# A change to a kernel

A Trainium2 kernel in Tile. Each change is traced through the code before it is run; then its result is given, and at the end why.

## The inputs

From the reference program:

~~~python
D_MODEL = 1024
BATCH = 1
SEQ = 1024
DEPTH = 2
CHUNK = 64
Q_BLOCK = 128
NORM_EPS = 1e-6
SB_HEADS = 8
SB_HEAD_DIM = 64
SB_WIDTH = SB_HEADS * SB_HEAD_DIM
POOL_WINDOWS = (2, 4, 8, 16)
POOL_GROUPS = len(POOL_WINDOWS)
POOL_WIDTH = D_MODEL - SB_WIDTH
POOL_GROUP_DIM = POOL_WIDTH // POOL_GROUPS
EVEN_IN_WIDTH = 3 * SB_WIDTH + POOL_WIDTH
EVEN_MIX_WIDTH = SB_WIDTH + POOL_WIDTH
GLA_HEADS = 4
GLA_KEY_WIDTH = D_MODEL // 2
GLA_VALUE_WIDTH = D_MODEL
GLA_KEY_DIM = GLA_KEY_WIDTH // GLA_HEADS
GLA_VALUE_DIM = GLA_VALUE_WIDTH // GLA_HEADS
GLA_GATE_RANK = 16
GLA_TAU = 16.0
ODD_IN_WIDTH = 2 * GLA_KEY_WIDTH + 2 * GLA_VALUE_WIDTH + GLA_GATE_RANK
FFN_HIDDEN = 2816
CONV_WIDTH = 3
N_EVEN = (DEPTH + 1) // 2
N_ODD = DEPTH // 2
kernel_name = "hybrid_stickbreak_pool_gla_convffn"
_drawn_inputs = setup_inputs
def setup_inputs(seed: int = 0) -> dict:
    key = jax.random.key(seed)
    ks = jax.random.split(key, 20)
    f32 = jnp.float32
    def nrm(k, shape, scale):
        return jax.random.normal(k, shape, f32) * scale
    return {
        "x": nrm(ks[0], (BATCH, SEQ, D_MODEL), 1.0),
        "mix_norm_even": 1.0 + nrm(ks[1], (N_EVEN, D_MODEL), 0.02),
        "w_in_even": nrm(ks[2], (N_EVEN, D_MODEL, EVEN_IN_WIDTH), D_MODEL ** -0.5),
        "sb_q_gain": 1.0 + nrm(ks[3], (N_EVEN, SB_HEAD_DIM), 0.02),
        "sb_k_gain": 1.0 + nrm(ks[4], (N_EVEN, SB_HEAD_DIM), 0.02),
        "pool_w": nrm(ks[5], (N_EVEN, POOL_GROUPS, POOL_GROUP_DIM, POOL_GROUP_DIM), POOL_GROUP_DIM ** -0.5),
        "pool_scale": 1.0 + nrm(ks[6], (N_EVEN, POOL_WIDTH), 0.1),
        "w_out_even": nrm(ks[7], (N_EVEN, EVEN_MIX_WIDTH, D_MODEL), EVEN_MIX_WIDTH ** -0.5),
        "mix_norm_odd": 1.0 + nrm(ks[8], (N_ODD, D_MODEL), 0.02),
        "w_in_odd": nrm(ks[9], (N_ODD, D_MODEL, ODD_IN_WIDTH), D_MODEL ** -0.5),
        "gla_w_a2": nrm(ks[10], (N_ODD, GLA_GATE_RANK, GLA_KEY_WIDTH), GLA_GATE_RANK ** -0.5),
        "gla_b_a": nrm(ks[11], (N_ODD, GLA_KEY_WIDTH), 0.01),
        "gla_o_gain": 1.0 + nrm(ks[12], (N_ODD, GLA_VALUE_DIM), 0.02),
        "w_out_odd": nrm(ks[13], (N_ODD, GLA_VALUE_WIDTH, D_MODEL), GLA_VALUE_WIDTH ** -0.5),
        "ffn_norm": 1.0 + nrm(ks[14], (DEPTH, D_MODEL), 0.02),
        "ffn_w_up": nrm(ks[15], (DEPTH, D_MODEL, 2 * FFN_HIDDEN), D_MODEL ** -0.5),
        "ffn_conv_w": nrm(ks[16], (DEPTH, CONV_WIDTH, 2 * FFN_HIDDEN), CONV_WIDTH ** -0.5),
        "ffn_conv_b": nrm(ks[17], (DEPTH, 2 * FFN_HIDDEN), 0.01),
        "ffn_w_down": nrm(ks[18], (DEPTH, FFN_HIDDEN, D_MODEL), FFN_HIDDEN ** -0.5),
    }
def setup_inputs(seed=0):
    import zlib
    import numpy as np
    out = dict(_drawn_inputs(seed))
    spreads = {}
    factors = {'mix_norm_even': 2.816,
     'sb_q_gain': 8.0,
     'sb_k_gain': 8.0,
     'mix_norm_odd': 3.473,
     'gla_b_a': 22.145,
     'gla_o_gain': 21.871,
     'ffn_norm': 2.878,
     'ffn_conv_b': 6.012}
    for name, (base, spread) in spreads.items():
        noise = np.random.default_rng([zlib.crc32(name.encode()), seed]).standard_normal(out[name].shape)
        drawn = base * np.exp(spread * noise) if base else spread * noise
        out[name] = __import__('jax').numpy.asarray(drawn.astype(out[name].dtype))
    for name, factor in factors.items():
        out[name] = (out[name] * factor).astype(out[name].dtype)
    return out
~~~

## The kernel

This version passes the check below. Parts that the changes do not touch are left out, as marked.

~~~python
import itertools
from contextlib import ExitStack
from types import SimpleNamespace
import numpy as np
import concourse.bass as bass
import concourse.tile as tile
from concourse import mybir
from concourse.masks import make_identity
from concourse._compat import with_exitstack
F32 = mybir.dt.float32
R32 = mybir.dt.float32r
AF = mybir.ActivationFunctionType
ALU = mybir.AluOpType
P = 128
T = 1024
D = 1024
KT = D // P
NT = T // P
# ... lines 19 to 22 left out
NPAIR = HEADS // 2
POOLG = 4
HALO = 16
GH = 4
# ... lines 27 to 34 left out
C_MIXE = 0
C_FFN0 = 8
C_MIXO = 16
# ... lines 38 to 68 left out
):
    nc = tc.nc
    V, S, G, PE = nc.vector, nc.scalar, nc.gpsimd, nc.tensor
# ... lines 72 to 74 left out
    wpool = ctx.enter_context(tc.tile_pool(name="wpool", bufs=2))
    hpool = ctx.enter_context(tc.tile_pool(name="hpool", bufs=16))
    small = ctx.enter_context(tc.tile_pool(name="small", bufs=2))
    xpool = ctx.enter_context(tc.tile_pool(name="xpool", bufs=11))
    psum = ctx.enter_context(tc.tile_pool(name="psum", bufs=1, space=PSUM))
    dram = ctx.enter_context(tc.tile_pool(name="dram", bufs=1, space=bass.MemoryType.DRAM))
    def slot(dtype, name):
        return xpool.tile([P, T], dtype, tag="x", name=name)
    turns = {}
    def share_out(**uses):
        turns.clear()
        turns.update({u: itertools.cycle(b) for u, b in uses.items()})
    def bank(tag):
        return psum.tile([P, 512], F32, tag=f"bank{next(turns[tag])}", name=tag)
    share_out(lin=(0, 1), z=(2, 3), t=(4, 5), d=(6, 7))
    HALVES = [slice(0, 512), slice(512, 1024)]
    ORDER = [0, 4, 1, 5, 2, 6, 3, 7]
    def load_split(src, pool=None, tags=("whi", "wlo", "wraw"), eng=None, nb=2, raw=None, parts=None,
                   fetched=None):
        srcs = src if isinstance(src, list) else [src]
# ... lines 95 to 98 left out
        elif raw is None:
            raw = (pool if len(tags) > 2 else wpool).tile([P, n], F32, tag=tags[2] if len(tags) > 2 else "wraw",
                                                      name="wraw", bufs=2 if "draw" in tags else 1)
        hi = pool.tile([P, n], R32, tag=tags[0], name="whi", bufs=nb)
        lo = pool.tile([P, n], R32, tag=tags[1], name="wlo", bufs=nb)
        def fetch(cs):
            if not isinstance(src, list):
                nc.sync.dma_start(raw[:, cs], src[:, cs])
                return
            c = 0
            for a in src:
                to = raw[:, c:c + a.free_size()]
                nc.sync.dma_start(to if len(a.shape) == 2 else to.rearrange("p (m k) -> p m k", k=a.shape[2]), a)
                c += a.free_size()
        def part(cs):
            if fetched is None:
                fetch(cs)
            S.copy(hi[:, cs], raw[:, cs])
            (eng or V).tensor_tensor(lo[:, cs], raw[:, cs], hi[:, cs].bitcast(F32), op=ALU.subtract)
# ... lines 118 to 121 left out
        return hi, lo
    def mm3(out, w, a, first, last):
# ... lines 124 to 129 left out
        for i in range(n):
            PE.matmul(out[i], wl, ah[i], start=False, stop=last)
    def halves(t):
        return [t[:, cs] for cs in HALVES]
    def run(*gens):
        for g in gens:
            for _ in g:
                pass
    class Filler:
        def __init__(self):
            self.gens, self.debt = [], 0.0
        def add(self, *gens):
            self.gens += gens
        def fill(self, us):
            self.debt += us
            n = 0
            while n < len(self.gens) and self.debt > 0:
                try:
                    c = next(self.gens[n])
                except StopIteration:
                    self.gens.pop(n)
                    continue
                if c is None:
                    n += 1
                else:
                    self.debt -= c
            if not self.gens:
                self.debt = 0.0
        def drain(self, others=()):
            others = list(others)
            while self.gens:
                for c in self.gens.pop(0):
                    behind = [self.gens, others]
                    while c is None and any(behind):
                        q = behind[0] or behind[1]
                        try:
                            if next(q[0]) is not None:
                                break
                        except StopIteration:
                            pass
                        else:
                            if q is others:
                                break
                            behind[0] = []
                            continue
                        q.pop(0)
            self.gens, self.debt = [], 0.0
# ... lines 177 to 181 left out
    def linear(src, h, evac, tag, ks=None, eng=None, late=None):
        w = load_split(src, eng=eng) if not isinstance(src, tuple) else src
        ks = ks or list(range(KT))
# ... lines 185 to 195 left out
    def linear_h(src, h, evac, ks=None, eng=None, tag="lin"):
        w = load_split(src, eng=eng) if not isinstance(src, tuple) else src
        ks = ks or list(range(KT))
# ... lines 199 to 206 left out
    class Norm:
# ... lines 208 to 210 left out
        def add(self, x, parts=None):
            k = len(self.h)
            hi = hpool.tile([P, T], R32, tag="h", name="h_hi")
            lo = hpool.tile([P, T], R32, tag="h", name="h_lo")
            g = pcol(self.col + k)
            for cs in parts or [slice(0, T)]:
                S.activation(hi[:, cs], x[:, cs], AF.Copy, scale=g)
                V.scalar_tensor_tensor(lo[:, cs], x[:, cs], g, hi[:, cs].bitcast(F32), op0=ALU.mult,
                                       op1=ALU.subtract)
            self.h.append((hi, lo))
            if k == 0:
                self.acc = self.acc_tile()
                S.activation(self.acc, x, AF.Square)
                return
            sq = self.sq_tile()
            S.activation(sq, x, AF.Square)
            (self.add_eng or (V if k == KT - 1 else G)).tensor_tensor(self.acc, self.acc, sq, op=ALU.add)
        def stats(self, tag):
            st = bank(tag)
            for j in range(NT):
                PE.matmul(st[:, 2 * j:2 * j + 2], self.acc[:, j * P:(j + 1) * P], ones[:, 0:2],
                          start=True, stop=True, skip_group_check=True)
            rt = small.tile([P, NT], F32, tag="rt", name="rt")
            S.activation(rt, st[:, 0:2 * NT].rearrange("p (j c) -> p j c", c=2)[:, :, 0],
                         AF.Sqrt, scale=1.0 / D, bias=epsc)
            V.reciprocal(rstd_tok, rt)
            self.dg = self.sq_tile()
            V.tensor_tensor(self.dg.rearrange("p (j m) -> p j m", m=P),
                            ident.unsqueeze(1).to_broadcast([P, NT, P]),
                            rstd_tok.unsqueeze(2).to_broadcast([P, NT, P]), op=ALU.mult)
        def spread(self, tags):
            for cs in HALVES:
                bc = bank(next(tags))
                PE.matmul(bc, ones, self.dg[:, cs], start=True, stop=True)
                S.copy(rstd_bc[:, cs], bc)
    class NormBlocks(Norm):
        def __init__(self, layer, gain_col, acc_tile, sq_tile, by_dma=True):
            Norm.__init__(self, gain_col, acc_tile, sq_tile)
            self.layer, self.n, self.by_dma = layer, 0, by_dma
            self.b11, self.b12, self.b21, self.b22 = [], [], [], []
# ... lines 251 to 258 stand in the diff
            nc.sync.dma_start(xs[m], x)
            g = pcol(self.col + m)
            if m < KT // 2:
                self.b11.append(self.block(x[:, 0:512], g))
                self.b12.append(self.block(x[:, 512:T], g))
            else:
                self.b21.append(self.block(x[:, 0:512], g))
                self.b22.append(self.block(x[:, 512:T], g))
            self.n += 1
            sq = self.acc_tile() if self.n == 1 else self.sq_tile()
            S.activation(sq, x, AF.Square)
            if self.n == 1:
                self.part = self.acc = sq
            elif not self.by_dma:
                V.tensor_tensor(self.acc, self.acc, sq, op=ALU.add)
            elif self.n < KT - 1:
                G.dma_start(self.part, sq, accum_op=ALU.add)
            elif self.n == KT - 1:
                self.acc = sq
            else:
                V.tensor_tensor(self.acc, self.acc, sq, op=ALU.add)
                V.tensor_tensor(self.acc, self.acc, self.part, op=ALU.add)
            if m < KT // 2:
                S.activation(x, x, AF.Copy, scale=g)
# ... lines 283 to 288 left out
    G.memset(ones, 1.0)
    epsc = const.tile([P, 1], F32, name="epsc")
    G.memset(epsc, EPS)
    ind2 = const.tile([P, 2], F32, name="ind2")
    G.memset(ind2, 0.0)
    G.memset(ind2[0:64, 0:1], 1.0)
    G.memset(ind2[64:128, 1:2], 1.0)
    rstd_bc = const.tile([P, T], F32, name="rstd_bc")
    rstd_tok = const.tile([P, NT], F32, name="rstd_tok")
# ... lines 298 to 302 left out
    ep = ev.enter_context(tc.tile_pool(name="even", bufs=2, reuse_waits="tile"))
    def etile(tag, dtype=F32, n=T, bufs=2):
        return ep.tile([P, n], dtype, tag=tag, name=tag, bufs=bufs)
    tri = etile("pw", F32, 528)[:, 0:P]
    G.affine_select(out=tri, in_=ones, compare_op=ALU.is_ge, fill=0.0,
                    base=0, pattern=[[1, P]], channel_multiplier=-1)
    S.copy(later, tri)
    S.activation(nbig, ident, AF.Copy, scale=-MASK)
    norm = Norm(C_MIXE, lambda: slot(F32, "nacc"), lambda: etile("kl"), V)
    for k in range(KT):
        xt = slot(F32, "xt")
        if k == 0:
            pq, pk = [], []
            w_q0 = load_split(wqk[0], eng=G, parts=pq)
            w_k0 = load_split(wqk[NPAIR], eng=G, raw=etile("kg", F32, T, 1), parts=pk)
# ... lines 318 to 324 left out
        norm.add(xt, HALVES if k == 0 else None)
    nc.sync.dma_start(prm[:, C_CONV:], par[:, C_CONV:])
    nc.sync.dma_start(cntc, cnt)
    h = norm.h
    vt = [None] * NPAIR
    def values(half):
        wt = [load_split(wv[half, c], ep if half == 0 else None, ("ath", "atl") if half == 0 else ("whi", "wlo"))
              for c in range(2)]
        for pp in range(2):
            vt[2 * half + pp] = [slot(R32, "vt") for _ in range(2)]
        for j in range(NT):
            ps = bank("lin")[:, 0:256]
            for k in range(KT):
                wh, wl = wt[k // 4]
# ... lines 339 to 343 left out
                PE.matmul(ps, mm_l, wh[:, sl], start=False, stop=k == KT - 1)
                yield 0.325
            rs = rstd_tok[:, j:j + 1]
            for pp in range(2):
                dst = vt[2 * half + pp][j // 4].rearrange("p (j h t d) -> p j h t d", j=4, h=2, t=2)[:, j % 4]
                src = ps[:, pp * P:(pp + 1) * P].rearrange("p (h d) -> p h d", h=2)
                S.activation(dst[:, :, 0, :], src, AF.Copy, scale=rs)
                V.scalar_tensor_tensor(dst[:, :, 1, :], src, rs, dst[:, :, 0, :].bitcast(F32),
                                       op0=ALU.mult, op1=ALU.subtract)
# ... lines 353 to 356 left out
    def load(name, src, **kw):
        loaded[name] = load_split(src, **kw)
    def qk_prep(p, start=None, then=None):
        if start is not None:
            qg = slot(F32, "qg")
        else:
            pair = qd, kd = [[dram.tile([P, T], F32, tag=f"{n}{p}_{i}", name=n) for i in range(2)] for n in "qk"]
        sc = small.tile([P, 2, NT, 2], F32, tag="sc", name="sc")
# ... lines 365 to 368 left out
        def stats(i):
            st = bank("t" if start is None else "d")
            for j in range(NT):
# ... lines 372 to 374 left out
            rb = rstd_tok.unsqueeze(2).to_broadcast([P, NT, 2])
            V.tensor_tensor(sc[:, i], st[:, 0:16].rearrange("p (j c) -> p j c", c=2), rb, op=ALU.mult)
            V.tensor_tensor(sc[:, i], sc[:, i], rb, op=ALU.mult)
        def q_evac(cs, ps):
            g = pcol(C_QG)
            if start is not None:
                S.activation(qg[:, cs], ps, AF.Copy, scale=g)
# ... lines 382 to 384 left out
            S.activation(t[:, 0:512], ps, AF.Copy, scale=g)
            V.scalar_tensor_tensor(t[:, 512:T], ps, g, t[:, 0:512].bitcast(F32), op0=ALU.mult, op1=ALU.subtract)
            square(0, cs, ps)
            for i in range(2):
                nc.sync.dma_start(qd[i][:, cs], t[:, HALVES[i]].bitcast(F32))
        kg = etile("kg", F32, T, 1)
        def k_evac(cs, ps):
            S.activation(kg[:, cs], ps, AF.Copy, scale=pcol(C_KG))
# ... lines 393 to 398 left out
        else:
            yield from primed(linear_h(loaded.get(("q", p), wqk[p]), h, q_evac, eng=G),
                             lambda: load(("k", p), wqk[NPAIR + p], eng=G))
# ... lines 402 to 404 left out
            for _ in range(KT):
# ... lines 406 to 409 left out
            for _ in range(W2):
# ... lines 411 to 414 left out
        S.activation(sf, sf, AF.Sqrt, scale=1.0 / HD, bias=epsc)
        V.reciprocal(sf, sf)
        V.tensor_tensor(sc, sc, rstd_tok.unsqueeze(1).unsqueeze(3).to_broadcast([P, 2, NT, 2]), op=ALU.mult)
        qsc = small.tile([P, 2, NT * 2], F32, tag="qsc", name="qsc", bufs=3)
# ... lines 419 to 428 left out
        for _ in range(W3):
            yield None
        for i, cs in enumerate(HALVES):
# ... lines 432 to 434 left out
            V.tensor_tensor(kg[:, cs], kg[:, cs], bc, op=ALU.mult)
# ... lines 436 to 439 left out
        else:
            preps[p] = qd, kd, qsc
# ... lines 442 to 445 left out
            nc.sync.dma_start(kd[0], t.bitcast(F32))
            nc.sync.dma_start(kd[1], kg)
        yield None
    heads = {}
    def stack(p, a, parts=(slice(0, T),), eng=G):
# ... lines 451 to 459 left out
        for cs in parts:
            S.copy(kh[r, cs], kg[r, cs])
            S.copy(qs[r, cs], qg[r, cs])
            eng.tensor_tensor(kl[r, cs], kg[r, cs], kh[r, cs].bitcast(F32), op=ALU.subtract)
            eng.tensor_tensor(qs[o, cs], qg[r, cs], qs[r, cs].bitcast(F32), op=ALU.subtract)
            G.tensor_scalar(kh[o, cs], kh[r, cs].bitcast(F32), 1.0, 0.0, op0=ALU.mult, op1=ALU.add)
            G.tensor_scalar(kl[o, cs], kl[r, cs].bitcast(F32), 1.0, 0.0, op0=ALU.mult, op1=ALU.add)
# ... lines 467 to 472 left out
    def pool_in(g, then):
        ob = o_b[g] = slot(F32, "o_b")
        praw[g] = etile("praw", F32, P, 2)
        nc.sync.dma_start(praw[g], poolw[g])
        yield from primed(linear_h(loaded["x", g], h, lambda cs, ps: V.tensor_tensor(
            ob[:, cs], ps, rstd_bc[:, cs], op=ALU.mult)), then)
        w = 2 << g
        pooled = []
        for i in (1, 0):
# ... lines 482 to 484 left out
            for s in range(g + 1):
                d = 1 << s
                nx = etile("pw", F32, 528)
                if i == 0:
                    G.tensor_scalar(nx[:, 0:d], cur[:, 0:d], 1.0, 0.0, op0=ALU.mult, op1=ALU.add)
                    G.tensor_tensor(nx[:, d:n], cur[:, d:n], cur[:, 0:n - d], op=ALU.add)
                else:
                    G.tensor_tensor(nx[:, 2 * d:n], cur[:, 2 * d:n], cur[:, d:n - d], op=ALU.add)
                cur = nx
            if i == 0:
                G.tensor_tensor(cur[:, 0:16], cur[:, 0:16], cntc[:, g], op=ALU.mult)
            cs = HALVES[i]
            V.scalar_tensor_tensor(ob[:, cs], cur[:, n - 512:n], 1.0 / w, ob[:, cs],
                                   op0=ALU.mult, op1=ALU.subtract)
    def pool_out(g, late=False):
        ob = o_b[g]
        gh, gl = load_split(poolw[g], ep, ("gh", "gl"), nb=1, fetched=praw[g])
        if late:
            ph, pl = (hpool.tile([P, T], R32, tag="h", name=n) for n in ("ph", "pl"))
# ... lines 504 to 507 left out
        for _ in range(W4):
            yield None
        for cs in HALVES:
            po = bank("t")
            mm3([po], (gh, gl), ([ph[:, cs]], [pl[:, cs]]), True, True)
            S.activation(ob[:, cs], po, AF.Copy, scale=pcol(C_PS + g))
# ... lines 514 to 519 left out
    first, last = [5, 6, 0, 1, 2, 7], [4, 3]
    def out_w(m):
        return [woe[m][:, P:6 * P], wol[0][:, m * P:(m + 1) * P]]
    def split_h(k):
        if k - NPAIR in o_d:
            return load_split(o_d[k - NPAIR], hpool, ("h", "h"), nb=16, eng=G)
        src = o_a[k] if k < NPAIR else o_b[k - NPAIR]
# ... lines 527 to 610 left out
        S.activation(z, z, AF.Sigmoid, scale=qsc[:, 0, col:col + 1])
# ... lines 612 to 620 left out
    def transpose(u):
        tp = bank("t")
        nb = u.n // P
        for jj in range(nb):
            PE.transpose(tp[:, jj * P:(jj + 1) * P], u.bt[:, jj * P:(jj + 1) * P], ident)
        at = u.grp["at"]
# ... lines 627 to 634 left out
    def outputs(grp):
        p, a, g, at = grp["p"], grp["a"], grp["g"], grp["at"]
# ... lines 637 to 646 left out
        vl = small.tile([P, 256], F32, tag="ov", name="ov", bufs=1)
# ... lines 648 to 666 left out
    fl = Filler()
# ... lines 668 to 673 left out
    fl.drain()
# ... lines 675 to 700 left out
    for s in range(-LAG, N):
        rate = 0.0
        if s + LAG < N:
            u = units[s + LAG]
            if (u.p, u.a) != cur:
                if (u.p, u.a) != (3, 1):
                    todo = seg[u.p, u.a]
                    if cur is not None:
                        fl.drain([g for g, _ in todo])
# ... lines 710 to 721 left out
        done = pend
# ... lines 723 to 732 left out
    fl.drain()
# ... lines 734 to 738 left out
    norm = NormBlocks(0, C_FFN0, lambda: slot(F32, "nacc"), lambda: slot(F32, "nsq"))
    ws = [load_split([woe[:, :, 0:P].rearrange("m p k -> p m k")]), load_split(wol[1])]
# ... lines 741 to 751 left out
    def accumulate(ws, acts, tags, after=None):
# ... lines 753 to 756 left out
    def winograd(up, nm, wt, us, tm, t1=lambda: hpool.tile([P, T], R32, tag="h", name="blk")):
        T0, T1 = HALVES
        def ut(name, n=T, dtype=R32):
            return up.tile([P, n], dtype, name=name, tag=name)
        raw_g, s12, s34 = (ut(n, T, F32) for n in ("raw_g", "s12", "s34"))
# ... lines 762 to 766 left out
            raws[i] = wpool.tile([P, T], F32, tag="wraw", name="wraw", bufs=1)
# ... lines 768 to 771 left out
        def sums(i):
# ... lines 773 to 775 left out
            V.tensor_tensor(s34[:, T0], raws[i][:, T0], raw_g[:, T0], op=ALU.subtract)
        def split_a11(i, to=None):
            A[i] = to or [wpool.tile([P, T], R32, tag=n, name=n) for n in ("whi", "wlo")]
            split(*A[i], raws[i])
        def split(hi, lo, src):
            S.copy(hi, src)
            V.tensor_sub(lo, src, hi.bitcast(F32))
        def split_s12():
            split(s12h, s12l, s12)
        def split_s34():
            split(s34h, s34l, s34)
        def split_a22():
            split(a22[:, T0], a22[:, T1], raw_g[:, T1])
        def prod(a, rt, ps, first=True):
            for k in range(4):
                sl = slice(k * P, (k + 1) * P)
                (wh, wl), (ah, al) = (a[0][:, sl], a[1][:, sl]), (rt[k][:, T0], rt[k][:, T1])
# ... lines 793 to 796 left out
        S.activation(ngain, prm[:, nm.col + 4:nm.col + 8], AF.Copy, scale=-1.0)
        rhs = {n: [None] * 4 for n in ("T1", "T2", "T3", "T4")}
        def rblock(n, k):
            if n == "T4" and k < 3:
                t = slot(R32, "T4")
            elif n == "T1":
                t = t1()
            else:
                t = ut(f"{n}_{k}")
            src = {"T1": x[k][:, T0], "T3": x[k][:, T1], "T2": x[k + 4][:, T1], "T4": x[k + 4][:, T0]}[n]
            split(t[:, T0], t[:, T1], src)
            rhs[n][k] = t
        def rsums(k):
            lo_, hi_, g, ng = x[k], x[k + 4], pcol(nm.col + k + 4), ngain[:, k:k + 1]
            V.tensor_tensor(lo_[:, T0], lo_[:, T1], lo_[:, T0], op=ALU.subtract)
            V.scalar_tensor_tensor(lo_[:, T1], hi_[:, T1], g, lo_[:, T1], op0=ALU.mult, op1=ALU.subtract)
            V.scalar_tensor_tensor(hi_[:, T1], hi_[:, T1], ng, lo_[:, T0], op0=ALU.mult, op1=ALU.add)
            V.scalar_tensor_tensor(hi_[:, T0], hi_[:, T0], g, hi_[:, T1], op0=ALU.mult, op1=ALU.add)
        def scaled(dst, cs):
            V.tensor_tensor(dst, dst, rstd_bc[:, cs], op=ALU.mult)
        class Pair:
            def __init__(self, i):
                self.i = i
                tmp, self.ua, self.ug = tm[i % 2], us[2 * i % 3], us[(2 * i + 1) % 3]
                self.p1, self.u2, self.u3 = tmp[:, T0], tmp[:, T1], tmp[:, T0]
# ... lines 822 to 826 left out
            def P5(self):
                prod((s12h[:, T0], s12l[:, T0]), rhs["T1"], self.B)
            def P6(self):
                prod((s12h[:, T1], s12l[:, T1]), rhs["T2"], self.A, False)
                S.copy(self.u2, self.A)
            def P2(self):
                prod((self.ah[:, T1], self.al[:, T1]), nm.b21, self.C)
                V.tensor_tensor(self.ua[:, T0], self.p1, self.C, op=ALU.add)
            def P7(self):
                prod((s34h[:, T0], s34l[:, T0]), rhs["T3"], self.A, False)
                S.copy(self.u3, self.A)
                V.tensor_tensor(self.ug[:, T1], self.u3, self.B, op=ALU.add)
            def P4(self):
                prod((a22[:, T0], a22[:, T1]), rhs["T4"], self.D)
            def D21(self):
                V.tensor_tensor(self.ug[:, T0], self.u3, self.D, op=ALU.add)
            def P3(self):
                prod((s34h[:, T1], s34l[:, T1]), nm.b22, self.B, False)
                V.tensor_tensor(self.ua[:, T1], self.u2, self.B, op=ALU.add)
        return SimpleNamespace(**{n: v for n, v in locals().items() if n in WNAMES.split()})
    WNAMES = 'load_g load_a load_s4 sums split split_a11 split_a22 split_s12 split_s34 rblock rsums scaled Pair raw_g s12 s34 s12h s12l s34h s34l a22'
    def ffn(layer, nm, after, ow, mixt, onward=None):
        ev = ExitStack()
        up = ev.enter_context(tc.tile_pool(name=f"up{layer}", bufs=1, reuse_waits="tile"))
        T0, T1 = HALVES
        def raw_a(i):
            raw = wpool.tile([P, T], F32, tag="wraw", name="wraw", bufs=1)
            nc.sync.dma_start(raw, wup[layer, i])
            hi = wpool.tile([P, T], R32, tag="whi", name="whi")
            lo = wpool.tile([P, T], R32, tag="wlo", name="wlo")
            S.copy(hi, raw)
            V.tensor_sub(lo, raw, hi.bitcast(F32))
            return raw, hi, lo
# ... lines 860 to 863 left out
        rblock, rsums, scaled, Pair = w.rblock, w.rsums, w.scaled, w.Pair
        s12, s34, s12h, s12l, s34h, s34l = w.s12, w.s34, w.s12h, w.s12l, w.s34h, w.s34l
        loads = (load_g, load_a, load_s4)
        def conv(m, u, c):
            b = C_CONV + (layer * 2 * FT + m) * 4
            S.activation(c, u, AF.Identity, scale=pcol(b + 2), bias=pcol(b + 3))
            V.scalar_tensor_tensor(c[:, 1:], u[:, :T - 1], pcol(b + 1), c[:, 1:],
                                   op0=ALU.mult, op1=ALU.add)
            V.scalar_tensor_tensor(c[:, 2:], u[:, :T - 2], pcol(b), c[:, 2:],
                                   op0=ALU.mult, op1=ALU.add)
        AHEAD = 3
        first = []
        for i, hl, raw, tag in ((0, (s12h, s12l), s12, "lin"), (FT, (s34h, s34l), s34, "z")):
# ... lines 877 to 879 left out
        def plain_tile(w, ps, n):
# ... lines 881 to 883 left out
            mm3(ps, (w[0][:, sl], w[1][:, sl]), ([t[:, T0] for t in rt], [t[:, T1] for t in rt]),
                n == 0, n == KT - 1)
# ... lines 886 to 888 left out
        def plain(i, tags, amid=None):
            w, ps = raw_a(i)[1:], [bank(t) for t in tags]
            for n in range(KT):
# ... lines 892 to 896 left out
        add_tiles(ow, mixt, otags, ORDER[:AHEAD])
        for n, m in enumerate(ORDER):
            if n >= AHEAD:
                add_tiles(ow, mixt, otags, [m])
# ... lines 901 to 903 left out
        for k in range(4):
            rsums(k)
            for n in ("T4", "T2", "T3"):
                rblock(n, k)
        for n in range(KT - AHEAD, KT):
# ... lines 909 to 911 left out
        def evacuate(ps):
            us.append(slot(F32, "u"))
            for cs, b in zip(HALVES, ps):
                V.tensor_tensor(us[-1][:, cs], b, rstd_bc[:, cs], op=ALU.mult)
        for b in [b for _, b in first] + [ps]:
            evacuate(b)
        ps = plain(FT + 1, ("lin", "z"))
        for k in range(4):
            rblock("T1", k)
# ... lines 921 to 927 left out
        tm += [slot(F32, "tm") for _ in range(2)]
        cs_ = [slot(F32, "c") for _ in range(3)]
        acts = []
        down = []
        def first_down():
            for f, raw in ((0, s12), (1, s34)):
                w = load_split(wdn[layer, f])
                nc.sync.dma_start(raw, acts[f])
                t = [hpool.tile([P, T], R32, tag="h", name="act") for g in ("ahi", "alo")]
# ... lines 937 to 939 left out
        for i in range(FT):
# ... lines 941 to 944 left out
            elif i == 1:
                ua, ug = us[2], us[0]
                for cs, b in zip(HALVES, ps):
                    V.tensor_tensor(ug[:, cs], b, rstd_bc[:, cs], op=ALU.mult)
            else:
# ... lines 950 to 968 left out
                scaled(ug[:, T1], T1)
# ... lines 970 to 985 left out
                scaled(ua[:, T1], T1)
# ... lines 987 to 992 left out
            V.tensor_tensor(ca, ca, cg, op=ALU.mult)
            act = dram.tile([P, T], F32, tag=f"act{layer}_{i}", name="act")
            nc.sync.dma_start(act, ca)
            acts.append(act)
        for m in range(KT):
            x[m] = slot(F32, "x")
# ... lines 999 to 1004 left out
        for gi, n in enumerate(DGROUPS):
            last = gi == len(DGROUPS) - 1
            ws, hl = [], []
            for _ in range(n):
                if gi == 0:
                    w, t = down[f]
                else:
                    w = load_split(wdn[layer, f], dn, ("dhi", "dlo", "draw"), nb=6)
                    a32 = dn.tile([P, T], F32, tag="a32", name="a32")
                    nc.sync.dma_start(a32, acts[f])
                    if last:
                        t = [wpool.tile([P, T], R32, tag=g, name="act") for g in ("whi", "wlo")]
                    else:
                        t = [hpool.tile([P, T], R32, tag="h", name="act") for g in ("ahi", "alo")]
                    S.copy(t[0], a32)
                    G.tensor_tensor(t[1], a32, t[0].bitcast(F32), op=ALU.subtract)
                ws.append(w)
                hl.append(t)
                f += 1
            if last and onward is not None:
                then = onward(lambda src: load_split(src, dn, ("dhi", "dlo", "draw"), nb=6))
                accumulate(ws, hl, itertools.cycle(("z", "t", "d")),
                           lambda m: (after(m), next(then) if m >= 3 else None))
                for c in range(2):
                    raw = dn.tile([P, wov0.shape[2]], F32, tag="draw", name="draw", bufs=2)
                    ahead.append(load_split(wov0[c], raw=raw))
                run(then)
            else:
                accumulate(ws, hl, tags, after if last else None)
# ... lines 1034 to 1040 stand in the diff
    def blocks(k):
        return (norm.b11[k], norm.b12[k]) if k < 4 else (norm.b21[k - 4], norm.b22[k - 4])
    def linear_b(src, evac, tag, late=None):
        w = load_split(src) if not isinstance(src, tuple) else src
        ps = [bank(tag), bank(tag)]
        for k in range(KT):
            sl = slice(k * P, (k + 1) * P)
            rt = blocks(k)
            mm3(ps, (w[0][:, sl], w[1][:, sl]), ([t[:, T0] for t in rt], [t[:, T1] for t in rt]),
                k == 0, k == KT - 1)
            yield 1.3
        if late is not None:
            late.append(lambda: [evac(cs, p) for cs, p in zip(HALVES, ps)])
            return
        for cs, p in zip(HALVES, ps):
            evac(cs, p)
    def onward(load):
        return linear_b(load(wok[0]), lambda cs, ps: V.tensor_tensor(
            k0[0][:, cs], ps, rstd_bc[:, cs], op=ALU.mult), "lin", late=late)
    ffn(0, n0, lambda m: norm.add(m, x[m]), ws, [mix[k] for k in last], onward)
    def dt(name):
        return dram.tile([P, T], F32, tag=name, name=name)
    qd, kd, vhd, vld = ({(hd, a): dt(f"{n}{hd}_{a}") for hd in range(GH) for a in range(2)}
                        for n in ("qd", "kd", "vhd", "vld"))
    rd = {(hd, f): dt(f"rd{hd}_{f}") for hd in range(GH) for f in range(2)}
    ed = [dt(f"ed{hd}") for hd in range(GH)]
# ... lines 1067 to 1081 stand in the diff
            if jj == 0:
                vh, vl = to(a)
            ps = bank(next(tags))
            for k in range(KT):
                b = blocks(k)[a]
                hi, lo = b[:, jj * P:(jj + 1) * P], b[:, 512 + jj * P:512 + (jj + 1) * P]
                wh, wl = wt[k // 4]
                sl = slice((k % 4) * n, (k % 4 + 1) * n)
# ... lines 1090 to 1096 stand in the diff
            V.scalar_tensor_tensor(vl[:, fs], ps[:, 0:GDV], rs, vh[:, fs].bitcast(F32),
                                   op0=ALU.mult, op1=ALU.subtract)
            if hd == 0:
                S.activation(atok[:, j], ps[:, GDV:n], AF.Copy, scale=rs)
            if jj == 3:
# ... lines 1102 to 1109 stand in the diff
        alow, w2 = gin["a"], gin["w"] = slot(R32, "alow"), slot(R32, "w2s")
        w2s = gin["w"] = w2[:, 0:GH * GDK]
        zz, w2raw = w.raw_g, w.s34
        dma(w2raw[0:RANK, 0:GH * GDK], wa2)
        G.memset(zz, 0.0)
        S.copy(alow, zz)
        S.copy(w2s, zz[:, 0:GH * GDK])
        wr = w2raw[0:RANK, 0:GH * GDK]
        S.copy(w2s[0:RANK], wr)
        S.copy(w2s[32:32 + RANK], wr)
        V.tensor_sub(w2s[64:64 + RANK], wr, w2s[0:RANK].bitcast(F32))
        yield None
# ... lines 1122 to 1128 left out
    def gates(hds, tags, tiles):
        for hd, tag, (l1, l2) in zip(hds, tags, tiles):
            ba = pcol(C_BA + hd)
            for cs in HALVES:
                gp_ = bank(tag)
                PE.matmul(gp_, gin["w"][:, hd * GDK:(hd + 1) * GDK], gin["a"][:, cs], start=True, stop=True)
                S.activation(l1[:, cs], gp_, AF.Abs, bias=ba)
                V.tensor_scalar(l2[:, cs], gp_, ba, 0.0, op0=ALU.add, op1=ALU.min)
        for f in (AF.Sigmoid, AF.Ln):
            for l1, _ in tiles:
                S.activation(l1, l1, f)
        for hd, (l1, l2) in zip(hds, tiles):
            dec = decs[hd]
            lv = l1.rearrange("p (c t) -> p c t", t=64)
            mv = l2.rearrange("p (c t) -> p c t", t=64)
            V.tensor_tensor(dec, lv[:, :, 0], mv[:, :, 0], op=ALU.add)
            V.tensor_tensor(lv[:, :, 0:63], lv[:, :, 1:64], mv[:, :, 1:64], op=ALU.add)
            G.memset(lv[:, :, 63:64], 0.0)
            for c in range(NCH):
                rev = lv[:, c, ::-1]
                V.tensor_tensor_scan(rev, ones[:, 0:64], rev, 0.0, op0=ALU.mult, op1=ALU.add)
            V.tensor_tensor(dec, dec, lv[:, :, 0], op=ALU.add)
# ... lines 1151 to 1157 stand in the diff
        V.tensor_tensor(k32, k32, e, op=ALU.mult)
        yield
        for a in range(2):
            tp = bank("td"[a])
            for jj in range(4):
                j = 4 * a + jj
                PE.transpose(tp[:, jj * P:(jj + 1) * P], k32[:, j * P:(j + 1) * P], ident)
# ... lines 1165 to 1182 stand in the diff
    norm.stats("z")
    next(v)
    next(v)
# ... lines 1186 to 1196 stand in the diff
    dma(qraw, woq[0])
    next(v)
    w.split(*qw, qraw)
    run(v)
    g = gate_inputs()
    next(g)
    q32 = slot(F32, "q32")
    q = linear_b(tuple(qw), lambda cs, ps: V.tensor_tensor(q32[:, cs], ps, rstd_bc[:, cs], op=ALU.mult), "z")
    for _ in range(4):
        next(q)
    run(g)
    for _ in range(3):
        next(q)
# ... lines 1210 to 1216 stand in the diff
        for c, (hi, lo) in enumerate(to):
            raw = wpool.tile([P, T], F32, tag="wraw", name="wraw", bufs=1)
            dma(raw, wov[hd - 1][c])
            w.split(hi, lo, raw)
        return to
    FIRST, SECOND = range(4), range(4, NT)
    vtags = itertools.cycle("td")
    v = v_proj(2, SECOND, v_weights(2), lambda a: (slot(R32, "vst"), w.a22), v_store(2), vtags)
    next(v)
    w3 = v_weights(3, [(w.s12h, w.s12l), (w.s34h, w.s34l)])
    run(v)
    v = v_proj(3, SECOND, w3, lambda a: (slot(R32, "vst"), w.a22), v_store(3), vtags)
    next(v)
    w1 = v_weights(1)
    next(v)
    gates((2, 3), ("lin", "z"), [(w.raw_g, w.s34), (w.s12, lz)])
    run(v)
    v = v_proj(1, [*SECOND, *FIRST], w1, lambda a: (slot(R32, "vst"), slot(R32, "vst")), v_store(1), vtags)
    for _ in range(4):
# ... lines 1236 to 1241 left out
    w.split_a11(0, [slot(R32, "a11") for _ in range(2)])
# ... lines 1243 to 1247 left out
    us += [hpool.tile([P, T], F32, tag="h", name="u") for _ in range(3)]
    tm += [hpool.tile([P, T], F32, tag="h", name="tm"), slot(F32, "tm")]
    ks, head0 = {}, {}
    N = len(PAIRS)
    def fetch(hd, a, key, tile_):
        t = tile_()
        dma(t, {"q": qd, "k": kd, "vh": vhd, "vl": vld}[key][hd, a])
        return t
    for i in range(N):
# ... lines 1257 to 1264 left out
        elif i == 2:
# ... lines 1266 to 1268 left out
        elif i == 3:
            queries(2, us[1])
            queries(3, us[2])
            k32 = slot(F32, "k32")
            dma(k32, raw0["k"])
            ks[0] = keys(0, k32)
            next(ks[0])
        elif i == 4:
            q32 = slot(F32, "q32")
            dma(q32, raw0["q"])
            queries(0, q32)
# ... lines 1280 to 1296 left out
        w.scaled(ug[:, T1], T1)
# ... lines 1298 to 1306 left out
        elif i == 3:
# ... lines 1308 to 1317 left out
        w.scaled(ua[:, T1], T1)
# ... lines 1319 to 1321 left out
        if i == N - 2:
            for key in ("k", "vh", "vl"):
                head0[key] = fetch(0, 0, key, lambda: slot(R32, "h0"))
    wf = v_weights(2)
    ev.close()
    ev = ExitStack()
    op = ev.enter_context(tc.tile_pool(name="odd", bufs=1, reuse_waits="tile"))
    def ring(tag):
        return lambda: op.tile([P, T], R32, tag=tag, name=tag, bufs=3)
    heads = {(hd, a): {} for hd in range(GH) for a in range(2)}
    heads[0, 0].update(head0)
    def fetch_half(hd, a):
        for key in ("k", "vh", "vl", "q"):
            if key not in heads[hd, a]:
                heads[hd, a][key] = fetch(hd, a, key, ring(key))
    sr = {}
    def fetch_r(hd):
        for f in range(2):
            sr[hd, f] = op.tile([P, T], F32, tag="r", name="r32", bufs=2)
            dma(sr[hd, f], rd[hd, f])
    def recur(hd, fl, us_, at):
        dec = decs[hd]
        oraw = []
        ss = small.tile([P, NT], F32, tag="ss", name="ss")
        st_prev = None
        todo = None
        def read(j, sh, sl_):
            q = heads[hd, j // 4]["q"]
            o = (j % 4) * P
            if j % 4 == 0:
                oraw.append(slot(F32, "oraw").rearrange("p (a d) -> p a d", d=GDV))
# ... lines 1353 to 1362 left out
        for j in range(NT):
# ... lines 1364 to 1371 left out
            for half in range(2):
# ... lines 1373 to 1375 left out
                PE.matmul(up, hv["k"][r, ks_], hv["vh"][r, vs_], start=True, stop=False)
                PE.matmul(up, hv["k"][r, ks_], hv["vl"][r, vs_], start=False, stop=False)
                PE.matmul(up, hv["k"][r, kl_], hv["vh"][r, vs_], start=False, stop=True)
# ... lines 1379 to 1381 left out
                else:
                    V.scalar_tensor_tensor(st, st_prev, dec[:, c:c + 1], up, op0=ALU.mult, op1=ALU.add)
# ... lines 1384 to 1386 left out
            fl.fill(us_ / NT / 2)
# ... lines 1388 to 1390 left out
            fl.fill(us_ / NT / 2)
        fl.drain()
        read(*todo)
        return oraw, ss
    def gated(hd, oraw, ss):
        S.activation(ss, ss, AF.Sqrt, scale=1.0 / GDV, bias=epsc)
        V.reciprocal(ss, ss)
        for j in range(NT):
            oj = oraw[j // 4][:, j % 4]
            if j < NT // 2:
                S.activation(oj, oj, AF.Copy, scale=ss[:, j:j + 1])
            else:
                G.tensor_scalar(oj, oj, ss[:, j:j + 1], 0.0, op0=ALU.mult, op1=ALU.add)
        yield None
        mixt = [[hpool.tile([P, T], R32, tag="h", name=n) for n in ("mh", "ml")] for _ in range(2)]
        for jh, cs in enumerate(HALVES):
# ... lines 1407 to 1410 left out
            for f in range(2):
                r = sr[hd, f]
                V.scalar_tensor_tensor(r[:, cs], tps[f], pcol(C_OG + f), r[:, cs],
                                       op0=ALU.mult, op1=ALU.mult)
                S.copy(mixt[f][0][:, cs], r[:, cs])
                V.tensor_sub(mixt[f][1][:, cs], r[:, cs], mixt[f][0][:, cs].bitcast(F32))
            yield mixt
    ltags = itertools.cycle(("lin", "z"))
    def outputs_of(ws, acts):
        for m in range(KT):
            sl = slice(m * P, (m + 1) * P)
            for cs in HALVES:
                ps = bank(next(ltags))
# ... lines 1424 to 1480 stand in the diff
    next(g2)
    def in3(j):
        if j == 2:
            mixt[2] = next(g2)
        elif j == 3:
            ow[2] = [out_w(4, op, ("q", "k"), nb=3), out_w(5, op, ("vh", "vl"), nb=3)]
        elif j == 4:
            run(g2)
        elif j == 5:
            fetch_r(3)
    o3 = recur(3, fl, 20.0, {j: (lambda j=j: in3(j)) for j in range(NT)})
    g3 = gated(3, *o3)
    next(g3)
    del fl.drain
    fl.drain()
    o = outputs_of(ow[2], mixt[2])
    for _ in range(4):
        next(o)
    mixt[3] = next(g3)
    for _ in range(4):
# ... lines 1501 to 1504 left out
    ow = [load_split(woo[2 * GH - 2]), load_split(woo[2 * GH - 1])]
    ev.close()
    nnorm = NormBlocks(1, C_FFN1, lambda: slot(F32, "nacc"), lambda: slot(F32, "nsq"))
    ffn(1, nnorm, lambda m: [nc.sync.dma_start(yT[m * P:(m + 1) * P, cs], x[m][:, cs]) for cs in HALVES],
        ow, mixt)
# ... lines 1510 to 1519 left out
def kernel(**inputs):
# ... lines 1521 to 1536 left out
    pos = np.arange(1, 17, dtype=np.float64)
# ... lines 1538 to 1554 left out
    args = [nc.dram_tensor(k, v.shape, _mybir.dt.from_np(v.dtype), kind="ExternalInput").ap()
            for k, v in arrays.items()]
    out = nc.dram_tensor("out_yT", (D, T), _mybir.dt.from_np(np.dtype("float32")), kind="ExternalOutput").ap()
# ... lines 1558 to 1561 left out
~~~

## The check

Each version is built for the chip and then run in the instruction-level simulator with its race detector on. The run must end, and the outputs must be finite and agree with the reference within bounds. A version can fail by a data race, a semaphore race, a deadlock, NaN or inf, wrong values, a read of memory that it has not written, or a refusal by the build. The simulator fills memory that was never written with NaN and refuses most reads of bytes that still belong to an earlier tile. Tile gives a tile its slot at its first write; tiles of one tag take their slots in the order in which the code first writes them, while other ready work may be reordered; a deadlock over slots is found when the kernel is built. The race detector takes semaphore waits and drains, with what follows from them, as order. Queue order serves between TensorE's matmuls and transposes, except in the row-tile case below; on another engine it does not order a compute instruction's write after an earlier compute instruction's read, whatever the distance. It also counts as data races, when nothing orders them, two engines on one PSUM bank and 32-partition quadrant, reads included; two matmuls from different row tiles of one tiling mode into one bank and quadrant; and two Pool instructions in which different Q7 cores both read or both write the same 16 partitions, the cores being counted from each operand's start partition. A wait on an engine's compute instruction covers its earlier compute instructions. Most reads of SBUF or PSUM bytes last written under another tensor's name are refused, padding included.

## Change 1, to the kernel above

~~~diff
--- before.py
+++ after.py
@@ -251,8 +251,8 @@
         def block(self, src, g=None):
             t = hpool.tile([P, T], R32, tag="h", name="blk")
             hi, lo = t[:, 0:512], t[:, 512:T]
-            S.activation(hi, src, AF.Copy, scale=g)
-            V.scalar_tensor_tensor(lo, src, g, hi.bitcast(F32), op0=ALU.mult, op1=ALU.subtract)
+            self.last = (S.activation(hi, src, AF.Copy, scale=g).ins,
+                         V.scalar_tensor_tensor(lo, src, g, hi.bitcast(F32), op0=ALU.mult, op1=ALU.subtract).ins)
             return t
         def add(self, m, x):
             xs[m] = dram.tile([P, T], F32, tag=f"xs{self.layer}_{m}", name="xs")
@@ -1034,7 +1034,7 @@
         ev.close()
     DGROUPS = [2, 3, 3, 3, 3, 3, 3, 2]
     n0 = norm
-    norm = NormBlocks("m", C_MIXO, lambda: slot(F32, "nacc"), lambda: slot(F32, "nsq"), by_dma=False)
+    norm = NormBlocks("m", C_MIXO, lambda: slot(F32, "nacc"), lambda: slot(F32, "nsq"))
     n0.sq_tile = lambda: slot(F32, "ndg")
     T0, T1 = HALVES
     late, ahead, k0 = [], [], []
@@ -1067,15 +1067,15 @@
     raw0 = {n: dt(f"raw0{n}") for n in "kq"}
     decs = [small.tile([P, NCH], F32, tag="dec", name="dec", bufs=GH) for _ in range(GH)]
     atok = small.tile([P, NT, RANK], F32, tag="atok", name="atok", bufs=1)
-    def dma(dst, src):
-        nc.sync.dma_start(*(a.bitcast(F32) if a.dtype == R32 else a for a in (dst, src)))
+    def dma(dst, src, by=None):
+        (by or nc.sync).dma_start(*(a.bitcast(F32) if a.dtype == R32 else a for a in (dst, src)))
     ev = ExitStack()
     gp = ev.enter_context(tc.tile_pool(name="oddp", bufs=1, reuse_waits="tile"))
     us, tm = [], []
     PAIRS = ([(wok[1], wok[2]), (wok[3], woq[1]), (woq[2], woq[3])]
              + [(wor[2 * hd], wor[2 * hd + 1]) for hd in range(GH)])
     w = winograd(gp, norm, lambda i: PAIRS[i], us, tm, t1=lambda: slot(R32, "T1"))
-    def v_proj(hd, js, wt, to, done, tags):
+    def v_proj(hd, js, wt, to, done, tags, fine=False):
         n = GDV + (RANK if hd == 0 else 0)
         for j in js:
             a, jj = divmod(j, 4)
@@ -1090,7 +1090,9 @@
                 PE.matmul(ps[:, 0:n], hi, wh[:, sl], start=k == 0, stop=False)
                 PE.matmul(ps[:, 0:n], hi, wl[:, sl], start=False, stop=False)
                 PE.matmul(ps[:, 0:n], lo, wh[:, sl], start=False, stop=k == KT - 1)
-            yield 2.6
+                if fine and k < KT - 1:
+                    yield 0.325
+            yield 0.325 if fine else 2.6
             rs = rstd_tok[:, j:j + 1]
             fs = slice(jj * GDV, (jj + 1) * GDV)
             S.activation(vh[:, fs], ps[:, 0:GDV], AF.Copy, scale=rs)
@@ -1102,8 +1104,8 @@
                 done(a, vh, vl)
     def v_store(hd):
         def done(a, vh, vl):
-            dma(vhd[hd, a], vh)
-            dma(vld[hd, a], vl)
+            dma(vhd[hd, a], vh, G)
+            dma(vld[hd, a], vl, G)
         return done
     gin = {}
     def gate_inputs():
@@ -1151,7 +1153,7 @@
         for hd, (l1, _) in zip(hds, tiles):
             S.activation(l1, l1, AF.Exp, scale=1.0 / TAU)
             S.activation(decs[hd], decs[hd], AF.Exp, scale=1.0 / TAU)
-            dma(ed[hd], l1)
+            dma(ed[hd], l1, G)
     def keys(hd, k32):
         e = slot(F32, "e")
         dma(e, ed[hd])
@@ -1165,18 +1167,19 @@
             t = slot(R32, "kst")
             S.copy(t[:, T0], tp)
             V.tensor_sub(t[:, T1], tp, t[:, T0].bitcast(F32))
-            dma(kd[hd, a], t)
+            dma(kd[hd, a], t, G)
     def queries(hd, q32):
         for a, cs in enumerate(HALVES):
             t = slot(R32, "qst")
             S.activation(t[:, T0], q32[:, cs], AF.Copy, scale=GDK ** -0.5)
             V.scalar_tensor_tensor(t[:, T1], q32[:, cs], GDK ** -0.5, t[:, T0].bitcast(F32),
                                    op0=ALU.mult, op1=ALU.subtract)
-            dma(qd[hd, a], t)
+            dma(qd[hd, a], t, G)
     def r_gate(hd, f, u):
         S.activation(u, u, AF.Silu)
-        dma(rd[hd, f], u)
+        dma(rd[hd, f], u, G)
     k0.append(w.s34)
+    last_hi, last_lo = norm.last
     v0to = [(w.s12h, w.s12l), (w.s34h, w.s34l)]
     v = v_proj(0, range(NT), ahead, lambda a: v0to[a], v_store(0), itertools.cycle("td"))
     next(v)
@@ -1186,11 +1189,12 @@
     norm.spread(itertools.repeat("z"))
     for f in late:
         f()
-    dma(raw0["k"], w.s34)
+    dma(raw0["k"], w.s34, G)
     for k in range(4):
-        w.rsums(k)
-        for n in ("T4", "T2", "T3", "T1"):
-            w.rblock(n, k)
+        with tc.issue_after(last_lo), tc.issue_after(last_hi):
+            w.rsums(k)
+            for n in ("T4", "T2", "T3", "T1"):
+                w.rblock(n, k)
         next(v)
     qw = [w.s12h, w.s12l]
     qraw = wpool.tile([P, T], F32, tag="wraw", name="wraw", bufs=1)
@@ -1210,7 +1214,7 @@
     lz = slot(F32, "l2")
     gates((0, 1), ("lin", "td"[0]), [(w.raw_g, w.s34), (w.s12, lz)])
     run(q)
-    dma(raw0["q"], q32)
+    dma(raw0["q"], q32, G)
     def v_weights(hd, to=None):
         if to is None:
             return [load_split(wov[hd - 1][c]) for c in range(2)]
@@ -1424,57 +1428,70 @@
                 for k, (wk, ak) in enumerate(zip(ws, acts)):
                     mm3([ps], (wk[0][:, sl], wk[1][:, sl]), ([ak[0][:, cs]], [ak[1][:, cs]]),
                         k == 0, k == len(ws) - 1)
-                yield 0.65 * len(ws)
+                    if k < len(ws) - 1:
+                        yield 0.65
+                yield 0.65
                 V.tensor_tensor(x[m][:, cs], x[m][:, cs], ps, op=ALU.add)
     def early(hd, wt):
-        return v_proj(hd, FIRST, wt, lambda a: (ring("vh")(), ring("vl")()), v_store(hd), ltags)
+        return v_proj(hd, FIRST, wt, lambda a: (ring("vh")(), ring("vl")()), v_store(hd), ltags, True)
     def out_w(f, *a, **kw):
         return load_split(woo[f], *a, **kw)
     mixt, ow = {}, {}
-    def reload_x():
-        for m in range(KT):
+    def reload_x(ms):
+        for m in ms:
             x[m] = slot(F32, "x")
             dma(x[m], xs[m])
     fetch_half(0, 0)
     fetch_half(0, 1)
     fl = Filler()
     fl.add(early(2, wf))
-    fl.fill(2.6)
+    fl.fill(1.3)
     nxt = {}
-    o0 = recur(0, fl, 10.4, {3: lambda: fetch_half(1, 0), 4: lambda: nxt.update(w=v_weights(3)),
-                             5: lambda: (fetch_half(1, 1), fetch_r(0))})
+    def in0(j):
+        if j == 1:
+            nxt["w"] = v_weights(3, [[slot(R32, "vw") for _ in range(2)] for _ in range(2)])
+        elif j == 3:
+            fetch_half(1, 0)
+        elif j == 5:
+            fetch_half(1, 1)
+            fetch_r(0)
+    o0 = recur(0, fl, 10.0, {j: (lambda j=j: in0(j)) for j in range(NT)})
     g0 = gated(0, *o0)
     next(g0)
-    fl.add(early(3, nxt["w"]))
+    v3 = early(3, nxt["w"])
+    fl.add(v3)
     def in1(j):
-        if j == 2:
+        if j == 0:
+            ow[1] = [out_w(2), out_w(3)]
+        elif j == 1:
+            fetch_half(2, 0)
+        elif j == 2:
             mixt[0] = next(g0)
-        elif j == 3:
-            fetch_half(2, 0)
-            ow[0] = [out_w(0, hpool, ("h", "h"), nb=16), out_w(1, hpool, ("h", "h"), nb=16)]
         elif j == 4:
             run(g0)
+            ow[0] = [out_w(0, hpool, ("h", "h"), nb=16), out_w(1, hpool, ("h", "h"), nb=16)]
         elif j == 5:
             fetch_half(2, 1)
             fetch_r(1)
-            reload_x()
-        elif j == 6:
-            ow[1] = [out_w(2), out_w(3)]
-    o1 = recur(1, fl, 16.0, {j: (lambda j=j: in1(j)) for j in range(NT)})
+            reload_x(FIRST)
+    def keep(fl):
+        fl.drain = lambda: None
+    keep(fl)
+    o1 = recur(1, fl, 7.0, {j: (lambda j=j: in1(j)) for j in range(NT)})
     g1 = gated(1, *o1)
     next(g1)
+    del fl.drain
+    fl.drain()
+    reload_x(SECOND)
     mixt[1] = next(g1)
     run(g1)
     fl.add(outputs_of(ow[0] + ow[1], mixt[0] + mixt[1]))
-    fl.fill(5.2)
     def in2(j):
         if j == 3:
             fetch_half(3, 0)
         elif j == 5:
             fetch_half(3, 1)
             fetch_r(2)
-    def keep(fl):
-        fl.drain = lambda: None
     keep(fl)
     o2 = recur(2, fl, 18.0, {j: (lambda j=j: in2(j)) for j in range(NT)})
     g2 = gated(2, *o2)
~~~

### Trace

1. Hunks in order.
- `block` stores `self.last`, the raw S and V instructions of the newest block.
- The "m" norm drops `by_dma=False`, so its squares use `self.part` and Pool accumulate DMAs (tag "x").
- `dma` gains `by`. The stores to `vhd`, `vld`, `ed`, `kd`, `qd`, `rd` and `raw0` move to Pool.
- `v_proj` gains `fine`, with a yield after each k.
- `last_hi, last_lo` are taken, and `rsums`/`rblock` are traced under `tc.issue_after`.
- `outputs_of` yields per k.
- `reload_x` takes a list. The `v_weights(3)` splits move to four "x" slots.
- The recur schedules, fill amounts and `keep(fl)` change.

2. `self.last`. Every `add` calls `block` twice, so the attribute exists before `last_hi, last_lo = norm.last`; all eight `norm.add` calls are traced inside `ffn(0, ...)`. The tuple is (S instruction, V instruction), and it unpacks in that order. Both edges point from newer work to older work. Could the older work need the newer? The last block needs x[m] and an "h" tile. The "m" norm's 8 × 2 = 16 blocks fill `hpool` exactly, as they did before, and `rsums` supplies none of them. No cycle forms. Could the NoSync edge hide a real one? `rsums(3)` writes x[7], which a block read. The edge is described as an addition, and the access-history dependency is recorded separately.

3. Squares in the "m" norm.
- n=1 gives `part = acc = sq`.
- n=2..6 run `G.dma_start(self.part, sq, accum_op=ALU.add)`.
- n=7 sets `acc = sq`.
- n=8 adds sq, then part.

All eight squares are counted once. Accumulate is allowed only from Pool, and both operands are F32 in SBUF. The DMA page warns that two accumulates on the same bytes lose additions unless the completion semaphore is waited on. Here each one writes `part`, a tile whose write history Tile tracks, so each waits for the one before. The final V add reads `part` after a tracked write.

4. Slots for that path. `xpool` has 11. Eight hold x[m]. The worst moment is n=8: part, acc (the n=7 tile) and the n=8 square, 8 + 3 = 11. The squares of n=2..6 need part plus at most two rotating slots, and each is released by its own DMA. `stats` then takes a slot for `dg`; part and the last square are already free. It fits exactly, with no tile waiting on a later one.

5. Pool stores. `dma(vhd[hd, a], vh, G)` bitcasts R32 to F32 on both sides, so nothing is cast. No PSUM operand appears: `w.s34`, `q32`, `t`, `l1` and `u` are SBUF. Is a fetch on `nc.sync` ordered after a store on Pool? Queues give no order, but the DRAM tiles are tracked and each fetch is traced after its store. `fetch_half(2, 0)` at in1(1) reads `vhd[2,0]`. `early(2)` ends no later than the real `fl.drain()` in recur 0, so the store precedes the fetch.

6. `v_proj` with `fine`. Seven yields of 0.325 and one more make 2.6, as before. The matmuls keep `start=k == 0` and `stop=k == KT - 1`. Can another group open in the same bank during a yield? The bank comes from `ltags`, whose printed users are `v_proj` and `outputs_of`. `fill` advances only gens[0] when the yield is not None, so one group is open at a time. The recurrence's own bank tag is in omitted lines.

7. The four `vw` slots. `v_weights(3, [[...],[...]])` goes through `for c, (hi, lo) in enumerate(to)`: raw [P,T] in `wpool`, then `w.split`, which touches only its arguments, so the closed `gp` pool does not matter. Count of tag "x":
- Recur 0: h0 3 + vw 4 + oraw 2 = 9.
- Recur 1 before in1(4): vw 4 + oraw0 2 + first oraw1 1 = 7.
- After `run(g0)` at j=4, oraw0 is free. in1(5) adds x[0..3], giving 4 + 1 + 4 = 9. The second oraw1 makes 10.
- `reload_x(SECOND)` comes after the real drain, when vw is free: 8 + 2 = 10.

In recur 1 the old version also reached 8 + 2 = 10, so any scratch slot in omitted lines has the same single spare there.

8. `hpool`, tag "h", 16. v3 runs over a=0 and keeps b11 and b21, 8 tiles, alive. It now ends after recur 1: fills are 7.0/16 = 0.4375 against 10.4 of work. Other "h" tiles meanwhile: mixt[0] 4 at in1(2) and ow[0] 4 at in1(4), so 8 + 8 = 16. Does gated(1) want more before v3 ends? `next(g1)` stops at `yield None`, ahead of its `mixt` tiles. `del fl.drain; fl.drain()` finishes v3, and only then does `mixt[1] = next(g1)` take 4. After that 4 + 4 + 4 = 12. In recur 3 mixt[2] brings 16, as before.

9. Rings "vh"/"vl", 3 slots each. Order of first writes: (0,1), e2, (1,0), (1,1), (2,0), v3, (2,1).
- e2: 1.3 + 0.625 per fill, first evacuation at about j=1; its store falls near the end of recur 0.
- (1,1) at in0(5) waits for (0,1) or e2. Neither depends on a later sync DMA, since other ready work may pass a waiting fetch.
- (2,0) at in1(1) takes the remaining free slot.
- v3's first evacuation comes when fills exceed 2.6: six give 2.625, in j=2. It needs (1,0), whose last reader is recur 1 at j=3.

Can j=3 proceed before v3's write? Its matmuls read the (1,0) tiles and no v3 output, and other ready work may pass the waiting write. v3's four `lin`/`z` banks may stall, but v3 has only four groups for them, so none of its matmuls waits behind that write, and no printed recurrence step needs them. (2,1) at in1(5) then waits for (1,1), free after j=7. No cycle.

10. "k" and "q" rings. (2,0) at in1(1) needs (0,1), whose last use ends recur 0. (2,1) at in1(5) needs (1,0): k is read through j=3, and q by `read` with its lag of one, done by j=4. This also closes.

11. `wpool`, two whi/wlo pairs. `wf` serves early(2), finished in recur 0. `ow[1]` at in1(0) takes both pairs. Since vw moved to "x", v3 holds none of them. `ow[0]` uses only the single wraw. Both are defined before `fl.add(outputs_of(ow[0] + ow[1], ...))`.

12. `outputs_of`. It reads all of x[0..7]; both reloads are traced earlier, from `xs[m]`, which the "m" norm wrote before scaling x. The final four `next(o)` now stop at other points; the rest of that consumer is in omitted lines. An early stop only postpones work if the generator is later run out.

13. `keep(fl)` before recur 1 sets the instance attribute, `del fl.drain` removes it, and the second `keep` sets it again for the later `del`. Every `del` has its attribute. FIRST and SECOND are defined before use.

14. Weighing. The riskiest new access is v3's late life: its reads of b11/b21 and the vw slots past recur 1. It is closed by `fl.drain()` standing before `reload_x(SECOND)` and `mixt[1] = next(g1)`. What remains is a slot cycle over tight counts (11 of 11, 16 of 16) or an effect in omitted lines. The forecast is a pass.

Verdict before the run: it passes the check (chance of passing: 83 in 100).

### Result

The version passed the check. It also gave the right result on a Trainium2 chip.

## Why change 1 passed

A near version deadlocked:

~~~text
DeadlockException: Deadlock detected!
Tile x_11893 (needed by I-11894, InstDMACopy from kernel.py::1071) is waiting for a slot of tag 'x' (without tag= or offset=, a tile's tag is its name) of pool 'xpool' (bufs=11); all of that tag's slots are held by oraw_11704, vw_11310, vw_11311, vw_11312, vw_11313, x_11881, x_11883, x_11885, x_11887, x_11889, x_11891.
Tile r32_12297 (needed by I-12298, InstDMACopy from kernel.py::1071) is waiting for a slot of tag 'r' of pool 'odd' (bufs=2); all of that tag's slots are held by r32_11877, r32_11879.
[cut]
~~~

From that version to this one:

~~~diff
--- before.py
+++ after.py
@@ -1438,6 +1438,6 @@
         return load_split(woo[f], *a, **kw)
     mixt, ow = {}, {}
-    def reload_x():
-        for m in range(KT):
+    def reload_x(ms):
+        for m in ms:
             x[m] = slot(F32, "x")
             dma(x[m], xs[m])
@@ -1474,5 +1474,5 @@
             fetch_half(2, 1)
             fetch_r(1)
-            reload_x()
+            reload_x(FIRST)
     def keep(fl):
         fl.drain = lambda: None
@@ -1483,4 +1483,5 @@
     del fl.drain
     fl.drain()
+    reload_x(SECOND)
     mixt[1] = next(g1)
     run(g1)
~~~

The tightest place in the near version is tag `x`, 11 slots. The change puts the four `vw` tiles there for `v3`, and with `keep(fl)` before `recur(1, ...)` and a fill of 7.0 against 10.4 of work, `v3` outlives that recurrence, so `vw` stays held.

The near version called `reload_x()` for all eight tiles in `in1(5)`. Its message lists one `oraw`, four `vw` and six `x` tiles: 1 + 4 + 6 = 11, and `x_11893`, the seventh reload, waits. By the stated rule that tiles of one tag are first written in code order, the eighth reload and the second `oraw` of `recur(1, ...)` stand behind it. The code frees `vw` only when `v3` has read it for the last time. What kept `v3` from ending is in the cut part; likely it is a wait that leads back to the stalled recurrence.

Here `reload_x(FIRST)` takes four: 4 + 1 + 4 = 9, and the second `oraw` makes 10. `reload_x(SECOND)` follows `fl.drain()`, so all of `v3` comes ahead of it in the code; then 8 + 2 = 10. The `r` wait in the message is likely a consequence: both slots belong to `fetch_r(1)`, whose readers are in the stalled `g1`.

The trace in hindsight. Step 7 decided it: it counted 4 + 1 + 4 = 9, then 10, and placed `reload_x(SECOND)` after the real drain, which is the line the near version lacks. Step 14 named the same line. Recounted, 16 × 0.4375 = 7.0 against 10.4, six fills = 2.625, and 8 + 4 + 4 = 16 all hold. Steps 7, 9 and 12 leaned on left-out recurrence lines or the left-out consumer of `o`; step 9's claim that no recurrence step needs the stalled banks was partly a guess. The pass settles the slot doubts over `x`, `h`, `vh` and `vl` for this build, and the chip gave the right result.

To carry over. When a change moves weights into a shared tag and lets their consumer run past a recurrence, count that tag at every later first write with those weights still held, and check that the writes which need their slots stand after the drain.
